# A change to a kernel

A Trainium2 kernel in Tile for eight cores. Each change is traced through the code before it is run; then its result is given, and at the end why.

## The inputs

From the reference program:

~~~python
D_MODEL = 1024
BATCH = 1
SEQ = 1024
DEPTH = 1
EPS = 1e-6
A_HEAD_DIM = 64
A_HEADS_PER_GROUP = 4
A_GROUPS = ((128, 1), (512, 4), (2048, 16))
A_HEADS = A_HEADS_PER_GROUP * len(A_GROUPS)
A_WIDTH = A_HEADS * A_HEAD_DIM
A_OUT = A_HEADS_PER_GROUP * A_HEAD_DIM
A_ROT_DIM = A_HEAD_DIM // 4
A_ROPE_THETA = 500000.0
B_HEADS = 8
B_NOPE = 64
B_ROPE = 32
B_QK = B_NOPE + B_ROPE
B_V = 64
B_Q_RANK = 512
B_KV_RANK = 256
B_ROPE_THETA = 10000.0
B_BLOCK = 128
B_OUT = B_HEADS * B_V
D_FF = 4 * D_MODEL
IN_A = 3 * A_WIDTH
IN_B = B_Q_RANK + B_KV_RANK + B_ROPE
IN_G = 2 * D_MODEL
IN_TOTAL = IN_A + IN_B + IN_G
kernel_name = "hybrid_dilated_swa_mla_block"
_drawn_inputs = setup_float32
def setup_float32(seed: int = 0) -> dict:
    key = jax.random.key(0)
    ks = jax.random.split(key, 18)
    f = jnp.float32
    def w(k, shape):
        return jax.random.normal(k, shape, f) * (shape[0] ** -0.5)
    def gain(k, n):
        return 1.0 + 0.05 * jax.random.normal(k, (n,), f)
    return {
        "x": jax.random.normal(ks[0], (BATCH, SEQ, D_MODEL), f),
        "norm_mix_pre": gain(ks[1], D_MODEL),
        "w_in": w(ks[2], (D_MODEL, IN_TOTAL)),
        "b_gate": 0.02 * jax.random.normal(ks[3], (IN_G,), f),
        "mla_q_norm": gain(ks[4], B_Q_RANK),
        "mla_w_uq": w(ks[5], (B_Q_RANK, B_HEADS * B_QK)),
        "mla_kv_norm": gain(ks[6], B_KV_RANK),
        "mla_w_ukv": w(ks[7], (B_KV_RANK, B_HEADS * (B_NOPE + B_V))),
        "w_o_a": w(ks[8], (A_OUT, D_MODEL)),
        "w_o_b": w(ks[9], (B_OUT, D_MODEL)),
        "w_out": w(ks[10], (D_MODEL, D_MODEL)),
        "norm_mix_post": gain(ks[11], D_MODEL),
        "norm_mlp_pre": gain(ks[12], D_MODEL),
        "w_ff1": w(ks[13], (D_MODEL, D_FF)),
        "w_ff2": w(ks[14], (D_FF, D_MODEL)),
        "norm_mlp_post": gain(ks[15], D_MODEL),
    }
def setup_float32(seed=0):
    import zlib
    import numpy as np
    out = dict(_drawn_inputs(seed))
    spreads = {}
    factors = {'b_gate': 8.0}
    for name, (base, spread) in spreads.items():
        noise = np.random.default_rng([zlib.crc32(name.encode()), seed]).standard_normal(out[name].shape)
        drawn = base * np.exp(spread * noise) if base else spread * noise
        out[name] = __import__('jax').numpy.asarray(drawn.astype(out[name].dtype))
    for name, factor in factors.items():
        out[name] = (out[name] * factor).astype(out[name].dtype)
    return out
def setup_inputs():
    return {k: jnp.asarray(v).astype(jnp.bfloat16) for k, v in setup_float32(0).items()}
~~~

## The kernel

This version passes the check below.

~~~python
import ml_dtypes
import numpy as np
from contextlib import ExitStack
import concourse.bass as bass
import concourse.tile as tile
from concourse import mybir
from concourse.kernels.custom_comms.operand import DstId, remote_transfer
from concourse.libnrt import PhysicalAddress, get_dma_mask_from_physical, logical_to_physical_core_id
from concourse.masks import make_identity
F32 = mybir.dt.float32
BF16 = mybir.dt.bfloat16
ACT = mybir.ActivationFunctionType
ALU = mybir.AluOpType
AX = mybir.AxisListType
P = 128
NC = 8
EPS = 1e-6
ALL = ("core_a", "core_b", "hbm")
NEG = -1.0e30
GROUPS = [list(range(NC))]
WIN = (0, 24, 56, 80)
QS = [min(max(16 * b - 8, 0), 96) for b in range(8)]
def input_shard_spec() -> dict[str, tuple]:
    return {
        "mla_w_uq": (None, ALL),
        "mla_w_ukv": (None, ALL),
        "w_ff1": (None, "hbm"),
        "w_ff2": ("hbm", None),
    }
def _tables():
    tok = np.arange(1024, dtype=np.float64)
    fa = 500000.0 ** (-(np.arange(8) * 2.0 / 16))
    fb = 10000.0 ** (-(np.arange(16) * 2.0 / 32))
    aa = (tok[:, None].astype(np.float32) * fa.astype(np.float32)[None]).astype(np.float64)
    ab = (tok[:, None].astype(np.float32) * fb.astype(np.float32)[None]).astype(np.float64)
    cs = np.concatenate(
        [np.cos(aa), np.sin(aa), 0.125 * np.cos(aa), 0.125 * np.sin(aa), np.cos(ab), np.sin(ab)], axis=1
    )
    cs = cs.reshape(128, 8, 64).transpose(1, 0, 2).astype(np.float32)
    order = (np.arange(128)[None, :] * 8 + np.arange(8)[:, None]).reshape(-1)
    sc = 96.0 ** -0.5
    ct = np.cos(ab[order]).T * sc
    st = np.sin(ab[order]).T * sc
    qt = np.concatenate([ct, ct, st, st], axis=0)
    masks = np.zeros((8, 128, 1408), np.float32)
    i = np.arange(128)
    r = np.arange(8)
    for c in range(8):
        t = 8 * i + c
        m0 = np.full((128, 8, 48), NEG)
        for j in range(4):
            ks = 8 * (WIN[j] + np.arange(48))[None, :] + r[:, None]
            tq = t[32 * j : 32 * j + 32]
            m0[32 * j : 32 * j + 32] = np.where(np.abs(tq[:, None, None] - ks[None]) <= 64, 0.0, NEG)
        masks[c, :, 0:384] = m0.reshape(128, 384)
        sub = 2 * i + c // 4
        k1 = 2 * i[:, None] + np.array([c // 4, 1 - c // 4])[None, :]
        masks[c, :, 384:640] = np.where(np.abs(sub[:, None, None] - k1.T[None]) <= 64, 0.0, NEG).reshape(128, 256)
        same = np.where((i[:, None] % 2) == (i[None, :] % 2), 0.0, NEG)
        masks[c, :, 640:768] = same
        for b in range(8):
            k0 = 8 * (16 * b + i % 16) + i // 16
            masks[c, :, 768 + 32 * b : 800 + 32 * b] = np.where(np.abs(k0[:, None] - t[None, QS[b] : QS[b] + 32]) <= 64, 0.0, NEG)
        masks[c, :, 1024:1280] = np.where(np.abs(k1[:, :, None] - sub[None, None, :]) <= 64, 0.0, NEG).reshape(128, 256)
        masks[c, :, 1280:1408] = same
    return cs, qt.astype(ml_dtypes.bfloat16), masks.astype(ml_dtypes.bfloat16)
def kernel(tc: tile.TileContext, ins: dict, outs: list) -> None:
    nc = tc.nc
    cs_np, qt_np, mk_np = _tables()
    cs_d = nc.inline_tensor(cs_np, name="rope_rows")
    qt_d = nc.inline_tensor(qt_np, name="rope_cols")
    mk_d = nc.inline_tensor(mk_np, name="band_masks")
    with ExitStack() as es:
        const = es.enter_context(tc.sbuf_pool(name="const", bufs=1))
        wp = es.enter_context(tc.sbuf_pool(name="wp", bufs=7))
        mm = es.enter_context(tc.psum_pool(name="mm", bufs=4))
        big = es.enter_context(tc.psum_pool(name="big", bufs=2))
        at = const
        def mm_tile(shape, dt=F32):
            return mm.tile(shape, dt, name="mm", tag="mm")
        def big_tile():
            return big.tile([P, 1024], F32, name="big", tag="big")
        def bc(ap, shape):
            return ap.to_broadcast(shape)
        warm = const.tile([P, 1], F32, name="warm")
        nc.vector.memset(warm[:], 0.0)
        nc.scalar.activation(warm[:], warm[:], ACT.Exp)
        es.enter_context(tc.manual_schedule(engines={mybir.EngineType.PE, mybir.EngineType.SP}))
        g_pre = const.tile([P, 8], BF16, name="g_pre")
        nc.scalar.dma_start(out=g_pre[:], in_=ins["norm_mix_pre"][:].rearrange("(p k) -> p k", k=8))
        SYNC = mybir.DependencyInfo(mybir.DependencyClass.Sync, mybir.DependencyReason.DATA)
        NOSYNC = mybir.DependencyInfo(mybir.DependencyClass.NoSync, mybir.DependencyReason.DATA)
        queue = []
        def wload(out, in_, after=None):
            d = nc.sync.dma_start(out=out, in_=in_)
            if len(queue) >= 3:
                tc.add_manual_dep(d.ins, queue[-3].ins.name, SYNC, reason="keep few weight loads in flight")
            if after is not None:
                tc.add_manual_dep(d.ins, after.ins.name, SYNC, reason="let the exchange go first")
            queue.append(d)
        win = ins["w_in"][:].rearrange("(p k) n -> p k n", k=8)
        def load_w(cols, src=win, after=None):
            t = wp.tile([P, 8, 512], BF16, name="w", tag="w")
            o = 0
            for a, b in cols:
                kk = 4 if b - a == 512 else 8
                for k in range(0, 8, kk):
                    wload(t[:, k : k + kk, o : o + b - a], src[:, k : k + kk, a:b], after)
                o += b - a
            return t
        def load_rows(src, lo, nk):
            t = wp.tile([P, 4, 1024], BF16, name="w", tag="w")
            for k in range(0, nk, 2):
                wload(t[:, k : k + 2, :], src.rearrange("(k p) n -> p k n", p=P)[:, lo + k : lo + k + 2, :])
            return t
        w_qc = wp.tile([P, 8, 512], BF16, name="w", tag="w")
        wload(w_qc[:, 0:2, :], win[:, 0:2, 2304:2816])
        pid = nc.sync.partition_id()
        x_sb = const.tile([P, 1024], BF16, name="x_sb")
        nc.sync.dma_start(out=x_sb[:], in_=ins["x"][0].rearrange("(i c) d -> i c d", c=NC)[:, bass.ds(pid, 1), :].squeeze(1))
        wload(w_qc[:, 2:5, :], win[:, 2:5, 2304:2816])
        wload(w_qc[:, 5:8, :], win[:, 5:8, 2304:2816])
        cs = const.tile([P, 64], F32, name="cs")
        nc.sync.dma_start(out=cs[:], in_=cs_d[bass.ds(pid, 1), :, :].squeeze(0))
        w_kv = load_w([(2816, 3104)])
        w_k = load_w([(768, 1280)])
        uq = const.tile([P, 4, 128], BF16, name="uq")
        ukv = const.tile([P, 2, 128], BF16, name="ukv")
        gq = const.tile([P, 4], BF16, name="gq")
        gkv = const.tile([P, 2], BF16, name="gkv")
        qtab = const.tile([P, 1024], BF16, name="qtab")
        with nc.allow_non_contiguous_dma(reason="small gains"):
            nc.sync.dma_start(out=uq[:, :, 0:96], in_=ins["mla_w_uq"][:].rearrange("(k p) n -> p k n", p=P))
            nc.sync.dma_start(out=ukv[:], in_=ins["mla_w_ukv"][:].rearrange("(k p) n -> p k n", p=P))
            nc.sync.dma_start(out=gq[:], in_=ins["mla_q_norm"][:].rearrange("(k p) -> p k", p=P))
            nc.sync.dma_start(out=gkv[:], in_=ins["mla_kv_norm"][:].rearrange("(k p) -> p k", p=P))
        nc.sync.dma_start(out=qtab[64:128, :], in_=qt_d[:, :])
        ident = const.tile([P, P], BF16, name="ident")
        make_identity(nc, ident[:])
        send_c = at.tile([P, 2, P], BF16, name="send_c")
        send_pe = at.tile([P, P], BF16, name="send_pe")
        send_q = at.tile([P, 4, P], BF16, name="send_q")
        send_k = at.tile([65, 8, P], BF16, name="send_k")
        send_v = [at.tile([P, 256], BF16, name=f"send_v{g}") for g in range(2)]
        kT = at.tile([97, 1024], BF16, name="kT")
        nc.vector.memset(kT[96:97, :], 1.0)
        k2a = at.tile([65, 4, P], BF16, name="k2a")
        v2 = at.tile([P, 4, P], BF16, name="v2")
        nc.vector.memset(v2[:, :, 64:128], 1.0)
        v1a = at.tile([P, 2, 4, P], BF16, name="v1a")
        nc.vector.memset(v1a[:, :, :, 64:128], 1.0)
        ones = const.tile([P, P], BF16, name="ones")
        nc.vector.memset(ones[:], 1.0)
        vb = at.tile([P, 8, 65], BF16, name="vb")
        nc.vector.memset(vb[:, :, 64:65], 1.0)
        pairs = const.tile([P, P], F32, name="pairs")
        for a in range(2):
            nc.vector.tensor_copy(pairs[:, 64 * a : 64 * a + 64], ident[:, 0:64])
            pairs_op = nc.vector.tensor_tensor(pairs[:, 64 * a : 64 * a + 64], pairs[:, 64 * a : 64 * a + 64], ident[:, 64:128], ALU.add)
        mhalf = const.tile([P, 1], F32, name="mhalf")
        nc.vector.memset(mhalf[:], -0.5)
        mone = const.tile([P, 1], F32, name="mone")
        nc.vector.memset(mone[:], -1.0)
        junk = const.tile([P, 1024], BF16, name="junk")
        def mean_sq(src, n, name, acc=None, scale=None, after=None):
            s = acc if acc is not None else const.tile([P, 1], F32, name=name)[:]
            w = src.shape[-1]
            op = nc.scalar.activation(junk[:, 0:w], src, ACT.Square, scale=n**-0.5 if scale is None else scale, accum_out=s)
            if after is not None:
                tc.add_manual_dep(op.ins, after.ins.name, NOSYNC, reason="the chunks first")
            return s
        def rpow(ms, name, eps):
            r = const.tile([P, 1], F32, name=name)
            t = const.tile([P, 1], F32, name=name + "_t")
            nc.gpsimd.tensor_scalar(t[:], ms, eps, None, ALU.add)
            nc.gpsimd.tensor_tensor(r[:], t[:], mhalf[:], ALU.pow)
            return r
        zeros = const.tile([P, 512], BF16, name="zeros")
        nc.gpsimd.memset(zeros[:], 0.0)
        def spin(n):
            pw = mm_tile([P, 512])
            for _ in range(n):
                nc.tensor.matmul(pw[:], lhsT=zeros[:, 0:P], rhs=zeros[:], start=True, stop=True)
        xr = const.tile([P, 8, P], BF16, name="xr")
        xT = const.tile([P, 8, P], BF16, name="xT")
        xs = const.tile([P, 1024], BF16, name="xs")
        def x_T(dst, src, b):
            pT = mm_tile([P, 4, P], BF16)
            for k in range(4):
                nc.tensor.transpose(pT[:, k, :], src[:, 4 * b + k :: 8], ident[:])
            return nc.vector.tensor_tensor(dst[:, 4 * b : 4 * b + 4, :], pT[:], bc(g_pre[:, 4 * b : 4 * b + 4].unsqueeze(2), [P, 4, P]), ALU.mult)
        spin(5)
        x_T(xr, x_sb, 0)
        xr_done = x_T(xr, x_sb, 1)
        msx = const.tile([P, 1], F32, name="msx")
        nc.gpsimd.tensor_scalar(msx[:], mean_sq(x_sb[:], 1024.0, "ssq_x"), EPS, None, ALU.add)
        rx = const.tile([P, 1], F32, name="rx")
        nc.gpsimd.tensor_tensor(rx[:], msx[:], mhalf[:], ALU.pow)
        eps_x = const.tile([P, 1], F32, name="eps_x")
        nc.gpsimd.tensor_scalar(eps_x[:], msx[:], EPS, None, ALU.mult)
        nc.gpsimd.tensor_scalar(cs[:, 32:64], cs[:, 32:64], rx[:], None, ALU.mult)
        xs_op = nc.vector.tensor_scalar(xs[:], x_sb[:], rx[:], None, ALU.mult)
        tc.add_manual_dep(xs_op.ins, xr_done.ins.name, NOSYNC, reason="the latents' chunks first")
        fillers = []
        def fill(n):
            while n > 0 and fillers:
                try:
                    next(fillers[0])
                    n -= 1
                except StopIteration:
                    fillers.pop(0)
        def finish(g):
            while g in fillers:
                fill(1)
        def queue_fill(g):
            fillers.append(g)
            return g
        def proj_steps(w, n, done):
            ps = mm_tile([P, 512])
            for k in range(8):
                nc.tensor.matmul(ps[:, 0:n], lhsT=xT[:, k, :], rhs=w[:, k, 0:n], start=(k == 0), stop=(k == 7))
                if k == 7:
                    done(ps)
                yield
        def proj(w, n):
            got = []
            for _ in proj_steps(w, n, got.append):
                pass
            return got[0]
        rt1 = at.tile([P, 128], F32, name="rt1")
        rt2 = at.tile([P, 128], F32, name="rt2")
        def rope(dst, src, heads, half, c_off, s_off):
            x4 = src.rearrange("p h (two f) -> p h two f", two=2)
            cc = bc(cs[:, c_off : c_off + half].unsqueeze(1).unsqueeze(1), [P, heads, 2, half])
            ss = bc(cs[:, s_off : s_off + half].unsqueeze(1).unsqueeze(1), [P, heads, 2, half])
            n = heads * 2 * half
            t1 = rt1[:, 0:n].rearrange("p (h two f) -> p h two f", two=2, f=half)
            t2 = rt2[:, 0:n].rearrange("p (h two f) -> p h two f", two=2, f=half)
            nc.vector.tensor_tensor(t1, x4, cc, ALU.mult)
            nc.vector.tensor_tensor(t2, x4, ss, ALU.mult)
            nc.vector.tensor_tensor(dst[:, :, 0:half], t1[:, :, 0, :], t2[:, :, 1, :], ALU.subtract)
            nc.vector.tensor_tensor(dst[:, :, half : 2 * half], t1[:, :, 1, :], t2[:, :, 0, :], ALU.add)
        ps = mm_tile([P, 512])
        for k in range(8):
            nc.tensor.matmul(ps[:], lhsT=xr[:, k, :], rhs=w_qc[:, k, :], start=(k == 0), stop=(k == 7))
            if k == 1:
                spin(2)
            if k in (4, 7):
                x_T(xT, xs, k // 5)
        rq = rpow(mean_sq(ps[:], 512.0, "ssq_q"), "rq", eps_x[:])
        qc = at.tile([P, 512], BF16, name="qc")
        nc.vector.tensor_scalar(qc[:], ps[:], rq[:], None, ALU.mult)
        ps = mm_tile([P, 512])
        for k in range(8):
            nc.tensor.matmul(ps[:, 0:288], lhsT=xr[:, k, :], rhs=w_kv[:, k, 0:288], start=(k == 0), stop=(k == 7))
        rkv = rpow(mean_sq(ps[:, 0:256], 256.0, "ssq_kv"), "rkv", eps_x[:])
        kvc = at.tile([P, 288], BF16, name="kvc")
        rope(kvc[:, 256:288].unsqueeze(1), ps[:, 256:288].unsqueeze(1), 1, 16, 32, 48)
        kv_op = nc.vector.tensor_scalar(kvc[:, 0:256], ps[:, 0:256], rkv[:], None, ALU.mult)
        kps = []
        ksteps = proj_steps(w_k, 512, kps.append)
        pT = mm_tile([P, 8, P], BF16)
        for k in range(4):
            nc.tensor.transpose(pT[:, k, :], qc[:, 128 * k : 128 * k + 128], ident[:])
        q_op = nc.vector.tensor_copy(send_q[:], pT[:, 0:4, :])
        tc.add_manual_dep(kv_op.ins, q_op.ins.name, NOSYNC, reason="the queries' latents first")
        for _ in range(4):
            next(ksteps)
        pK = mm_tile([P, 8, P], BF16)
        for k in range(2):
            nc.tensor.transpose(pK[:, k, :], kvc[:, 128 * k : 128 * k + 128], ident[:])
        nc.tensor.transpose(pK[64:96, 2, :], kvc[:, 256:288], ident[:])
        nc.vector.tensor_copy(send_c[:], pK[:, 0:2, :])
        ready = nc.vector.tensor_copy(send_pe[64:96, :], pK[64:96, 2, :])
        w_v = load_w([(1536, 2048)], after=ready)
        w_q0 = load_w([(0, 512)])
        w_2 = load_w([(512, 768), (1280, 1536)])
        masks = const.tile([P, 1408], BF16, name="masks")
        nc.sync.dma_start(out=masks[:], in_=mk_d[bass.ds(pid, 1), :, :].squeeze(0))
        w_v2 = load_w([(2048, 2304)])
        brow = const.tile([16, P], BF16, name="brow")
        nc.sync.dma_start(out=brow[:], in_=ins["b_gate"][:].rearrange("(n p) -> n p", p=P))
        w_g = [load_w([(3104 + 512 * j, 3616 + 512 * j)]) for j in range(4)]
        w_oa = load_rows(ins["w_o_a"][:], 0, 2)
        w_ob = load_rows(ins["w_o_b"][:], 0, 4)
        g_mp = const.tile([P, 1024], BF16, name="g_mp")
        nc.sync.dma_start(out=g_mp[:], in_=ins["norm_mix_post"][:].partition_broadcast(P))
        g_fp = const.tile([P, 512], BF16, name="g_fp")
        for hf in range(2):
            nc.sync.dma_start(out=g_fp[64 * hf : 64 * hf + 64, :], in_=ins["norm_mlp_post"][512 * hf : 512 * hf + 512].partition_broadcast(64))
        g_fpre = const.tile([P, 8], BF16, name="g_fpre")
        with nc.allow_non_contiguous_dma(reason="small gains"):
            nc.sync.dma_start(out=g_fpre[:], in_=ins["norm_mlp_pre"][:].rearrange("(k p) -> p k", p=P))
        w_out = [load_rows(ins["w_out"][:], 4 * j, 4) for j in range(2)]
        wf1 = ins["w_ff1"][:].rearrange("(k p) n -> p k n", p=P)
        w_f1 = [load_w([(512 * j, 512 * j + 512)], src=wf1) for j in range(4)]
        w_f2 = [load_rows(ins["w_ff2"][:], 4 * j, 4) for j in range(4)]
        def qk_rows(ps, lo, n, scale, name, coff):
            h = n // 64
            t = at.tile([P, n], BF16, name=name)
            nc.scalar.activation(t[:], ps[:, lo : lo + n], ACT.Copy, scale=scale)
            rope(t[:].rearrange("p (h e) -> p h e", e=64)[:, :, 0:16], ps[:, lo : lo + n].rearrange("p (h e) -> p h e", e=64)[:, :, 0:16], h, 8, coff, coff + 8)
            return t
        def heads_T(dst, s):
            pT = mm_tile([P, 8, P], BF16)
            n = s.shape[-1] // P
            for k in range(n):
                nc.tensor.transpose(pT[:, k, :], s[:, P * k : P * k + P], ident[:])
            nc.vector.tensor_copy(dst[0:64, 0 : 2 * n : 2, :], pT[0:64, 0:n, :])
            nc.vector.tensor_copy(dst[0:64, 1 : 2 * n : 2, :], pT[64:128, 0:n, :])
        def gather(dst, src, sem):
            inc = cc.remote_dma_broadcast_einops(dst[:].rearrange("p r s t -> p r (s t)"), src[:].rearrange("p s t -> p (s t)"), remote_sem=sem, repeat="R p f -> S p R f")
            cc.wait_inc(sem, inc, acquire=[dst[:]])
            return cc.triggers[-1]
        qa = at.tile([65, 12, P], BF16, name="qa")
        rows = {}
        def fill_q0(ps):
            rows["q0"] = qk_rows(ps, 0, 512, 0.125, "q01", 16)
        def fill_2(ps):
            rows["q2"] = qk_rows(ps, 0, 256, 0.125, "q2", 16)
            rows["k2"] = qk_rows(ps, 256, 256, 1.0, "k2", 0)
        def fill_v2(ps):
            nc.scalar.activation(v2[:, :, 0:64], ps[:, 0:256].rearrange("p (h e) -> p h e", e=64), ACT.Copy)
        gates = at.tile([P, 16, P], BF16, name="gates")
        bg = const.tile([P, 16], F32, name="bg")
        def gate_steps(j):
            if j == 0:
                pb = mm_tile([P, 16], BF16)
                nc.tensor.transpose(pb[:], brow[:], ident[0:16, 0:16])
                nc.vector.tensor_scalar(bg[:], pb[:], 0.5, None, ALU.mult)
            ps = mm_tile([P, 4, P])
            for m in range(4):
                for k in range(8):
                    nc.tensor.matmul(ps[:, m, :], lhsT=w_g[j][:, k, P * m : P * m + P], rhs=xT[:, k, :], start=(k == 0), stop=(k == 7))
                    if k == 3:
                        yield
                if m == 3:
                    for q in range(4):
                        n = 4 * j + q
                        nc.scalar.activation(gates[:, n, :], ps[:, q, :], ACT.Tanh, scale=0.5, bias=bg[:, n : n + 1])
                yield
        ev_c = at.tile([P, 8, 2, P], BF16, name="ev_c")
        ev_q = at.tile([P, 8, 4, P], BF16, name="ev_q", tag="evq")
        ev_k = at.tile([64, 8, 4, P], BF16, name="ev_k", tag="t16")
        ev_v = at.tile([P, 8, 256], BF16, name="ev_v", tag="t8")
        k1p = at.tile([65, 4, P], BF16, name="k1p")
        v1p = at.tile([P, 256], BF16, name="v1p")
        v0a = at.tile([P, 8, 4, P], BF16, name="v0a")
        for _ in ksteps:
            pass
        kT_pe = kT[64:96, :].rearrange("p (r t) -> p r t", t=P)
        ctx = ExitStack()
        cc = ctx.enter_context(tc.collective(replica_groups=GROUPS, shared_outs=[ev_c[:], kT_pe, ev_q[:], ev_k[:], ev_v[:], k1p[0:64], v1p[:]], sems=7))
        gather(ev_q, send_q, cc.sems[0])
        gather(ev_c, send_c, cc.sems[1])
        inc = cc.remote_dma_broadcast_einops(kT_pe, send_pe[64:96, :], remote_sem=cc.sems[2], repeat="R p f -> S p R f")
        cc.wait_inc(cc.sems[2], inc, acquire=[kT_pe])
        def gather_kv(after):
            inc = cc.remote_dma_broadcast_einops(ev_k[:].rearrange("p r s t -> p r (s t)"), send_k[0:64, 0:4, :].rearrange("p s t -> p (s t)"), remote_sem=cc.sems[3], repeat="R p f -> S p R f")
            tc.add_manual_dep(cc.triggers[-1].ins, after.ins.name, SYNC, reason="weights go first")
            cc.wait_inc(cc.sems[3], inc, acquire=[ev_k[:]])
            inc = cc.remote_dma_broadcast_einops(
                ev_v[:].rearrange_multi_partition("(r q) b f -> r q b f", r=8),
                send_v[0][:].rearrange_multi_partition("(b q) f -> b q f", b=8),
                remote_sem=cc.sems[4],
                repeat="R b q f -> S R q b f",
            )
            tc.add_manual_dep(cc.triggers[-1].ins, after.ins.name, SYNC, reason="weights go first")
            cc.wait_inc(cc.sems[4], inc, acquire=[ev_v[:]])
            for arm in tc.SwitchCoreId([mybir.EngineType.Pool], n=128):
                to = logical_to_physical_core_id(arm.logical ^ 4, 0, trn_type="TRN2")
                pa = PhysicalAddress.from_phys(to)
                mask = get_dma_mask_from_physical(arm.pa.phys, to)
                for sem, src, dst in ((cc.sems[5], send_k[0:64, 4:8, :].rearrange("p s t -> p (s t)"), k1p[0:64].rearrange("p s t -> p (s t)")), (cc.sems[6], send_v[1][:], v1p[:])):
                    cc.remote_dma_fused([remote_transfer(dst_ids=[DstId(rid=pa.rid, pnc=pa.pnc)], dma_engine_mask=mask, remote_sem=sem.sem, src=src, dst=dst)])
                for sem, dst in ((cc.sems[5], k1p[0:64]), (cc.sems[6], v1p[:])):
                    cc.wait_inc(sem, bin(mask).count("1"), acquire=[dst], expected_ns=3000)
        k01 = qk_rows(kps[0], 0, 512, 1.0, "k01", 0)
        spin(2)
        heads_T(send_k, k01)
        spin(2)
        g1_ = nc.vector.tensor_tensor(uq[:, :, 0:96], uq[:, :, 0:96], bc(gq[:].unsqueeze(2), [P, 4, 96]), ALU.mult)
        nc.vector.tensor_scalar(uq[:, :, 96:112], uq[:, :, 80:96], -1.0, None, ALU.mult)
        nc.vector.tensor_copy(uq[:, :, 112:128], uq[:, :, 64:80])
        g2_ = nc.vector.tensor_tensor(ukv[:], ukv[:], bc(gkv[:].unsqueeze(2), [P, 2, P]), ALU.mult)
        for g in (g1_, g2_):
            tc.add_manual_dep(g.ins, ready.ins.name, mybir.DependencyInfo(mybir.DependencyClass.NoSync, mybir.DependencyReason.DATA), reason="latents first")
        qT = at.tile([97, 1024], BF16, name="qT")
        rp = at.tile([P, 512], BF16, name="rp")
        for hf in range(2):
            sl = slice(512 * hf, 512 * hf + 512)
            if hf:
                ps = mm_tile([P, 512])
                for k in range(2):
                    for h2 in range(2):
                        nc.tensor.matmul(ps[64 * h2 : 64 * h2 + 64, :], lhsT=ukv[:, k, 0:64], rhs=ev_c[:, 4 * h2 : 4 * h2 + 4, k, :], start=(k == 0), stop=(k == 1))
                for h2 in range(2):
                    nc.scalar.activation(kT[0:64, 512 * h2 : 512 * h2 + 512], ps[64 * h2 : 64 * h2 + 64, :], ACT.Copy)
            ps = mm_tile([P, 512])
            for k in range(4):
                nc.tensor.matmul(ps[:], lhsT=uq[:, k, :], rhs=ev_q[:, 4 * hf : 4 * hf + 4, k, :], start=(k == 0), stop=(k == 3))
            nc.scalar.activation(qT[0:64, sl], ps[0:64, :], ACT.Copy, scale=96.0 ** -0.5)
            nc.vector.tensor_tensor(rp[64:128, :], ps[64:128, :], qtab[64:128, sl], ALU.mult)
            nc.vector.tensor_tensor(qT[64:96, sl], rp[64:96, :], rp[96:128, :], ALU.add)
        queue_fill(proj_steps(w_q0, 512, fill_q0))
        queue_fill(proj_steps(w_2, 512, fill_2))
        queue_fill(proj_steps(w_v2, 256, fill_v2))
        for j in range(4):
            queue_fill(gate_steps(j))
        zm = at.tile([P, 8], BF16, name="zm")
        pta = at.tile([P, 8, 1024], BF16, name="pta")
        pt = [pta[:, 4 * hf : 4 * hf + 4, :].rearrange("p a (b q) -> p (a b) q", b=2) for hf in range(2)]
        om = at.tile([P, 8, 64], BF16, name="om")
        rl = at.tile([P, 8], F32, name="rl")
        def mla_s(t):
            sp = big_tile()
            for n in range(2):
                nc.tensor.matmul(sp[:, 512 * n : 512 * n + 512], lhsT=qT[0:96, P * t : P * t + P], rhs=kT[0:96, 512 * n : 512 * n + 512], start=True, stop=True)
            return nc.vector.tensor_reduce(zm[:, t : t + 1], sp[:], axis=AX.X, op=ALU.max, negate=True)
        def mla_max(hf):
            ps = mm_tile([P, 4, P])
            for t in range(4):
                nc.tensor.matmul(ps[96:97, t, :], lhsT=zm[:, 4 * hf + t : 4 * hf + t + 1], rhs=ident[:], start=True, stop=True)
            row = ps[96:97, :, :].rearrange("p a b -> p (a b)")
            if hf == 0:
                nc.scalar.activation(qT[96:97, 0:512], row, ACT.Copy)
            else:
                nc.vector.tensor_copy(qT[96:97, 512:1024], row)
        def mla_st(hf, kt):
            ps = mm_tile([P, 512])
            nc.tensor.matmul(ps[:], lhsT=kT[:, P * kt : P * kt + P], rhs=qT[:, 512 * hf : 512 * hf + 512], start=True, stop=True)
            nc.scalar.activation(pt[hf][:, kt, :], ps[:], ACT.Exp)
        def mla_pv(hf, t, po):
            for kt in range(8):
                nc.tensor.matmul(po[:, t, 0:65], lhsT=pt[hf][:, kt, P * t : P * t + P], rhs=vb[:, kt, :], start=(kt == 0), stop=(kt == 7))
        def mla_norm(hf, po):
            nc.vector.reciprocal(rl[:, 4 * hf : 4 * hf + 4], po[:, :, 64:65].squeeze(2))
            nc.vector.tensor_tensor(om[:, 4 * hf : 4 * hf + 4, :], po[:, :, 0:64], bc(rl[:, 4 * hf : 4 * hf + 4].unsqueeze(2), [P, 4, 64]), ALU.mult)
        def mla_st2(hf, kt):
            ps = big_tile()
            for b in range(2):
                nc.tensor.matmul(ps[:, 512 * b : 512 * b + 512], lhsT=kT[:, P * (kt + b) : P * (kt + b) + P], rhs=qT[:, 512 * hf : 512 * hf + 512], start=True, stop=True)
            nc.scalar.activation(pt[hf][:, kt : kt + 2, :].rearrange("p a b -> p (a b)"), ps[:], ACT.Exp)
        mla_s(0)
        mla_s(1)
        ps = mm_tile([P, 8, 64])
        for q in range(8):
            for k in range(2):
                nc.tensor.matmul(ps[:, q, :], lhsT=ev_c[:, q, k, :], rhs=ukv[:, k, 64:128], start=(k == 0), stop=(k == 1))
        nc.scalar.activation(vb[:, :, 0:64], ps[:], ACT.Copy)
        vps = []
        vsteps = proj_steps(w_v, 512, vps.append)
        for t in (2, 3):
            for _ in range(4):
                next(vsteps)
            mla_s(t)
        for g in range(2):
            nc.scalar.activation(send_v[g][:], vps[0][:, 256 * g : 256 * g + 256], ACT.Copy)
        nc.vector.tensor_copy(v1a[:, 0, :, 0:64], send_v[1][:].rearrange("p (h e) -> p h e", e=64))
        k0a = at.tile([65, 4, 8, P], BF16, name="k0a", tag="evq")
        for keys in (send_k[64:65, 4:8, :], k1p[64:65], k2a[64:65], k0a[64:65]):
            one = nc.gpsimd.memset(keys, 1.0)
            tc.add_manual_dep(one.ins, ready.ins.name, NOSYNC, reason="latents first")
        fill(3)
        mla_max(0)
        fill(3)
        for i in range(4):
            last = mla_s(4 + i)
            if i == 1:
                gather_kv(last)
                ctx.close()
            mla_st(0, 2 * i)
            mla_st(0, 2 * i + 1)
            fill(1)
        fill(2)
        mla_max(1)
        fill(4)
        po = mm_tile([P, 4, P])
        for i in range(4):
            mla_st2(1, 2 * i)
            mla_pv(0, i, po)
            fill(1)
        mla_norm(0, po)
        fill(3)
        po = mm_tile([P, 4, P])
        for i in range(4):
            mla_pv(1, i, po)
        mla_norm(1, po)
        while "k2" not in rows:
            fill(1)
        heads_T(qa[:, 0:8, :], rows["q0"])
        pT = mm_tile([64, 8, P], BF16)
        for t in range(8):
            nc.tensor.transpose(pT[:, t, :], om[:, t, :], ident[:])
        ot = at.tile([64, 8, P], BF16, name="ot")
        nc.vector.tensor_copy(ot[:], pT[:])
        og = at.tile([64, 8, P], BF16, name="og")
        with tc.collective(replica_groups=GROUPS, shared_outs=[og[:]], sems=1) as cc:
            inc = cc.remote_dma_broadcast_einops(og[:], ot[:], remote_sem=cc.sems[0], rearrange="R p S f -> S p R f")
            cc.wait_inc(cc.sems[0], inc, acquire=[og[:]])
        fill(6)
        heads_T(qa[:, 8:12, :], rows["q2"])
        heads_T(k2a, rows["k2"])
        v0ones = nc.gpsimd.memset(v0a[:, :, :, 64:128], 1.0)
        tc.add_manual_dep(v0ones.ins, last.ins.name, NOSYNC, reason="latents first")
        for h in range(4):
            nc.vector.tensor_copy(k0a[0:64, h, :, :].rearrange("p b (r q) -> p b r q", r=8), ev_k[:, :, h, :].rearrange("p r (b q) -> p b r q", b=8))
        k1 = [send_k[:, 4:8, :], k1p]
        vcopies = [nc.vector.tensor_copy(v1a[:, 1, :, 0:64], v1p[:].rearrange("p (h e) -> p h e", e=64))]
        for n in range(2):
            vcopies.append(nc.vector.tensor_copy(v0a[:, 4 * n : 4 * n + 4, :, 0:64], ev_v[:, 4 * n : 4 * n + 4, :].rearrange("p b (h e) -> p b h e", e=64)))
        mx = at.tile([P, 4], F32, name="mx")
        sj = at.tile([P, 2, 2, 384], BF16, name="sj")
        mxb = at.tile([P, 4], BF16, name="mxb")
        sps = []
        order = {}
        def dil_s(h):
            sp = big_tile()
            sps.append(sp)
            for j in range(4):
                nc.tensor.matmul(sp[32 * j : 32 * j + 32, 0:384], lhsT=qa[0:64, h, 32 * j : 32 * j + 32], rhs=ev_k[:, :, h, WIN[j] : WIN[j] + 48], start=True, stop=True)
            for t in range(2):
                nc.tensor.matmul(sp[:, 512 + P * t : 640 + P * t], lhsT=qa[0:64, 4 + h, :], rhs=k1[t][0:64, h, :], start=True, stop=True)
            nc.tensor.matmul(sp[:, 768:896], lhsT=qa[0:64, 8 + h, :], rhs=k2a[0:64, h, :], start=True, stop=True)
            red = nc.vector.tensor_tensor_reduce(
                sj[:, h % 2, :, :],
                sp[:].rearrange("p (b f) -> p b f", b=2)[:, :, 0:384],
                masks[:, 0:768].rearrange("p (b f) -> p b f", b=2),
                1.0, -3.0e38, ALU.add, ALU.max, mx[:, h : h + 1],
            )
            if h == 0:
                for v in vcopies:
                    tc.add_manual_dep(red.ins, v.ins.name, NOSYNC, reason="values first")
            if h:
                tc.add_manual_dep(red.ins, order["diag", h - 1].ins.name, NOSYNC, reason="heads in turn")
            order["diag", h] = nc.vector.tensor_scalar(mxb[:, h : h + 1], mx[:, h : h + 1], -1.0, None, ALU.mult)
        def dil_row(h):
            row = sps[h][64:65, 896:1024]
            nc.tensor.matmul(row, lhsT=mxb[:, h : h + 1], rhs=ident[:], start=True, stop=True)
            nc.scalar.activation(qa[64:65, h::4, :], bc(row.unsqueeze(1), [1, 3, P]), ACT.Copy)
        pod = [mm_tile([P, 2, P]) for _ in range(2)]
        oaT = at.tile([P, 2, P], BF16, name="oaT")
        pds = []
        def dil_st(h):
            pd = at.tile([P, 640], BF16, name="pd", tag="pd", bufs=3)
            ps = big_tile()
            for b in range(8):
                nc.tensor.matmul(ps[:, 32 * b : 32 * b + 32], lhsT=k0a[:, h, b, :], rhs=qa[:, h, QS[b] : QS[b] + 32], start=(b == 0), stop=False)
            for t in range(2):
                nc.tensor.matmul(ps[:, 256 + P * t : 384 + P * t], lhsT=k1[t][:, h, :], rhs=qa[:, 4 + h, :], start=False, stop=(t == 1))
            nc.tensor.matmul(ps[:, 512:640], lhsT=k2a[:, h, :], rhs=qa[:, 8 + h, :], start=True, stop=True)
            order["dve", h] = nc.vector.tensor_tensor(ps[:, 0:640], ps[:, 0:640], masks[:, 768:1408], ALU.add)
            order["act", h] = nc.scalar.activation(pd[:], ps[:, 0:640], ACT.Exp)
            pds.append(pd)
        def dil_pv(h):
            pd = pds[h]
            out = pod[h // 2][:, h % 2, :]
            for t in range(2):
                nc.tensor.matmul(out, lhsT=v1a[:, t, h, :], rhs=pd[:, 256 + P * t : 384 + P * t], start=(t == 0), stop=False)
            nc.tensor.matmul(out, lhsT=v2[:, h, :], rhs=pd[:, 512:640], start=False, stop=False)
            for b in range(8):
                nc.tensor.matmul(out[:, QS[b] : QS[b] + 32], lhsT=v0a[:, b, h, :], rhs=pd[:, 32 * b : 32 * b + 32], start=False, stop=(b == 7))
        def dil_norm(h):
            pair, j = h // 2, h % 2
            rd = at.tile([64, P], F32, name="rd", tag="rd", bufs=2)
            nc.vector.reciprocal(rd[:], pod[pair][64:128, j, :])
            order["norm", h] = nc.vector.tensor_tensor(oaT[64 * j : 64 * j + 64, pair, :], pod[pair][0:64, j, :], rd[:], ALU.mult)
        obT = at.tile([P, 4, P], BF16, name="obT")
        m1 = at.tile([P, 8, P], BF16, name="m1")
        mixT = at.tile([P, 8, P], BF16, name="mixT")
        def mla_out(b):
            ps = mm_tile([P, 4, P])
            for m in range(4):
                for k in range(4):
                    n = P * (4 * b + m)
                    nc.tensor.matmul(ps[:, m, :], lhsT=w_ob[:, k, n : n + P], rhs=obT[:, k, :], start=(k == 0), stop=(k == 3))
            return nc.vector.scalar_tensor_tensor(m1[:, 4 * b : 4 * b + 4, :], gates[:, 8 + 4 * b : 12 + 4 * b, :], 1.0, ps[:], ALU.add, ALU.mult)
        dil_s(0)
        dil_s(1)
        fill(5)
        dil_row(0)
        fill(3)
        dil_row(1)
        dil_st(0)
        fill(2)
        dil_s(2)
        fill(2)
        dil_st(1)
        fill(2)
        dil_pv(0)
        dil_norm(0)
        dil_row(2)
        fill(3)
        dil_s(3)
        dil_st(2)
        fill(4)
        dil_pv(1)
        dil_norm(1)
        dil_row(3)
        fill(3)
        dil_st(3)
        dil_pv(2)
        dil_norm(2)
        ob0 = nc.vector.tensor_copy(obT[0:64, :, :], og[:, 0::2, :])
        ob1 = nc.scalar.activation(obT[64:128, :, :], og[:, 1::2, :], ACT.Copy)
        tc.add_manual_dep(ob0.ins, order["dve", 2].ins.name, NOSYNC, reason="after the dilated scores")
        tc.add_manual_dep(ob1.ins, order["act", 2].ins.name, NOSYNC, reason="after the dilated scores")
        fill(99)
        mla_out(0)
        dil_pv(3)
        dil_norm(3)
        late = mla_out(1)
        oas = [mm_tile([P, 4, P]) for _ in range(2)]
        for k, b in ((0, 0), (0, 1), (1, 0), (1, 1)):
            for m in range(4):
                n = P * (4 * b + m)
                nc.tensor.matmul(oas[b][:, m, :], lhsT=w_oa[:, k, n : n + P], rhs=oaT[:, k, :], start=(k == 0 and m == 0), stop=(k == 1 and m == 3))
        before = order["norm", 3]
        for b in range(2):
            if b:
                tc.add_manual_dep(late.ins, before.ins.name, NOSYNC, reason="parts in turn")
                before = late
            for m in (0, 2):
                n = 4 * b + m
                part = mixT[:, n : n + 2, :]
                one = nc.vector.scalar_tensor_tensor(part, gates[:, n : n + 2, :], 1.0, oas[b][:, m : m + 2, :], ALU.add, ALU.mult)
                if b + m:
                    tc.add_manual_dep(one.ins, before.ins.name, NOSYNC, reason="parts in turn")
                before = nc.vector.tensor_tensor(part, part, m1[:, n : n + 2, :], ALU.add)
        ssy = const.tile([P, 2], F32, name="ssy")
        yg = const.tile([P, 1024], F32, name="yg", tag="t8")
        h1 = const.tile([P, 1024], BF16, name="h1")
        pys = [mm_tile([P, 512]) for n in range(2)]
        for b in range(2):
            for n in range(2):
                for k in range(4 * b, 4 * b + 4):
                    nc.tensor.matmul(pys[n][:], lhsT=mixT[:, k, :], rhs=w_out[b][:, k - 4 * b, 512 * n : 512 * n + 512], start=(k == 0), stop=(k == 7))
        for n in range(2):
            sl = slice(512 * n, 512 * n + 512)
            py = pys[n]
            mean_sq(py[:], 1024.0, "", acc=ssy[:, n : n + 1])
            nc.vector.tensor_tensor(yg[:, sl], py[:], g_mp[:, sl], ALU.mult)
        sy = const.tile([P, 1], F32, name="sy")
        nc.gpsimd.tensor_scalar(sy[:], ssy[:, 1:2], ssy[:, 0:1], 4 * EPS, ALU.add, ALU.add)
        ry = const.tile([P, 1], F32, name="ry")
        ry_op = nc.gpsimd.tensor_tensor(ry[:], sy[:], mhalf[:], ALU.pow)
        hT = const.tile([P, 8, P], BF16, name="hT")
        g32 = const.tile([P, 8], F32, name="g32")
        g32_op = nc.gpsimd.tensor_copy(g32[:], g_fpre[:])
        tc.add_manual_dep(g32_op.ins, ry_op.ins.name, NOSYNC, reason="keeps the exchange's queue free")
        spin(6)
        pieces = ((0, 1), (1, 1), (2, 2), (4, 2), (6, 2))
        for lo, w in pieces:
            sl = slice(P * lo, P * lo + P * w)
            nc.vector.scalar_tensor_tensor(h1[:, sl], yg[:, sl], ry[:], x_sb[:, sl], ALU.mult, ALU.add)
        def h_chunks():
            def piece(lo, w):
                pT = mm_tile([P, 2, P], BF16)
                for k in range(w):
                    nc.tensor.transpose(pT[:, k, :], h1[:, P * (lo + k) : P * (lo + k + 1)], ident[:])
                for k in range(w):
                    c = lo + k
                    order["hT"] = nc.scalar.activation(hT[:, c, :], pT[:, k, :], ACT.Copy, scale=g32[:, c : c + 1])
            piece(*pieces[0])
            for n, (lo, w) in enumerate(pieces):
                if n + 1 < len(pieces):
                    piece(*pieces[n + 1])
                yield from range(lo, lo + w)
        mh = const.tile([P, 1], F32, name="mh")
        rm = const.tile([P, 2], F32, name="rm")
        rh2s, m2 = rm[:, 0:1], rm[:, 1:2]
        sets = tuple((32 * t, 32) for t in range(4))
        set_scale = [const.tile([P, 2], F32, name=f"set_scale{t}") for t in range(4)]
        h1r = [const.tile([P, 8 * rows], BF16, name=f"h1r{t}") for t, (lo, rows) in enumerate(sets)]
        g_fq = const.tile([P, 256], BF16, name="g_fq")
        quads = const.tile([P, P], F32, name="quads")
        def row_norm():
            nc.gpsimd.tensor_scalar(mh[:], mean_sq(h1[:], 1024.0, "ssq_h", after=order["hT"]), EPS, None, ALU.add)
            nc.gpsimd.tensor_tensor(m2, mh[:], mh[:], ALU.mult)
            nc.gpsimd.tensor_tensor(rh2s, mh[:], mone[:], ALU.pow)
            last = nc.gpsimd.tensor_scalar(rh2s, rh2s, 1.0 / 32.0, None, ALU.mult)
            for q in range(4):
                part = slice(32 * q, 32 * q + 32)
                h = 64 * (q // 2)
                one = nc.gpsimd.tensor_tensor(quads[:, part], pairs[:, 0:32], pairs[:, 32:64], ALU.add)
                tc.add_manual_dep(one.ins, last.ins.name, NOSYNC, reason="later")
                one = nc.gpsimd.tensor_copy(g_fq[part, :], g_fp[h : h + 32, 256 * (q % 2) : 256 * (q % 2) + 256])
                tc.add_manual_dep(one.ins, last.ins.name, NOSYNC, reason="later")
            for t, (lo, rows) in enumerate(sets):
                tok = slice(lo, lo + rows)
                w = 8 * rows
                for q in range(P // rows):
                    part = slice(rows * q, rows * q + rows)
                    nc.vector.tensor_copy(set_scale[t][part, :], rm[tok, :])
                    nc.vector.tensor_copy(h1r[t][part, :], h1[tok, w * q : w * q + w])
        def pair_send(cc, sem, dst, src):
            for arm in tc.SwitchCoreId([mybir.EngineType.Pool], n=128):
                to = logical_to_physical_core_id(arm.logical ^ 1, 0, trn_type="TRN2")
                pa = PhysicalAddress.from_phys(to)
                cc.remote_dma_fused(
                    [
                        remote_transfer(
                            dst_ids=[DstId(rid=pa.rid, pnc=pa.pnc)],
                            dma_engine_mask=get_dma_mask_from_physical(arm.pa.phys, to),
                            remote_sem=sem.sem,
                            src=src,
                            dst=dst,
                        )
                    ]
                )
        hP = const.tile([P, 8, P], BF16, name="hP")
        fP = const.tile([P, 1024], BF16, name="fP")
        fS = const.tile([P, 1024], BF16, name="fS")
        ffa = const.tile([P, 2, 16, P], BF16, name="ffa", tag="t16")
        ff = [ffa[:, s, :, :] for s in range(2)]
        def ff1(s, js, src, chunks=None):
            ps = [mm_tile([P, 4, P]) for _ in js]
            for k in chunks or range(8):
                for n, j in enumerate(js):
                    for m in range(4):
                        nc.tensor.matmul(ps[n][:, m, :], lhsT=w_f1[j][:, k, P * m : P * m + P], rhs=src[:, k, :], start=(k == 0 and m == 0), stop=(k == 7 and m == 3))
            for n, j in enumerate(js):
                rl_ = const.tile([P, 4, P], BF16, name="relu", tag="relu", bufs=2)
                nc.scalar.activation(rl_[:], ps[n][:], ACT.Relu)
                nc.vector.tensor_tensor(ff[s][:, 4 * j : 4 * j + 4, :], rl_[:], rl_[:], ALU.mult)
        every = pta
        cc = es.enter_context(tc.collective(replica_groups=GROUPS, shared_outs=[hP[:], fP[:], every[:]], sems=6))
        if True:
            ff1(0, (0, 1), hT, h_chunks())
            pair_send(cc, cc.sems[0], hP[:].rearrange("p k t -> p (k t)"), hT[:].rearrange("p k t -> p (k t)"))
            cc.wait_inc(cc.sems[0], 16, acquire=[hP[:]], expected_ns=3000)
            row_norm()
            ff1(0, (2,), hT)
            for j in range(4):
                ff1(1, (j,), hP)
            ff1(0, (3,), hT)
            for n in range(2):
                sl = slice(512 * n, 512 * n + 512)
                pp = mm_tile([P, 512])
                for m in range(16):
                    nc.tensor.matmul(pp[:], lhsT=ff[1][:, m, :], rhs=w_f2[m // 4][:, m % 4, sl], start=(m == 0), stop=(m == 15))
                if n == 0:
                    nc.vector.tensor_copy(fS[:, sl], pp[:])
                else:
                    nc.scalar.activation(fS[:, sl], pp[:], ACT.Copy)
            pair_send(cc, cc.sems[1], fP[:], fS[:])
            cc.wait_inc(cc.sems[1], 16, acquire=[fP[:]], expected_ns=3000)
        tiles = [every[:, :, 256 * t : 256 * t + 256] for t in range(4)]
        pfs = [mm_tile([P, 8 * rows]) for lo, rows in sets]
        ssfs, fgs = [], []
        def own_mm(t, lhsT, rhs, **kw):
            lo, rows = sets[t]
            w = 8 * rows
            for q in range(P // rows):
                nc.tensor.matmul(pfs[t][rows * q : rows * q + rows, :], lhsT=lhsT[:, lo : lo + rows], rhs=rhs[:, w * q : w * q + w], tile_position=(0, rows * q), **kw)
        def own_ff2(t, ms):
            for m in ms:
                own_mm(t, ff[0][:, m, :], w_f2[m // 4][:, m % 4, :], start=(m == 0), stop=False)
        def own_sum(t):
            own_mm(t, ident, fP, start=False, stop=True)
            ssfs.append(mean_sq(pfs[t][:], 1024.0, f"ssf{t}", scale=set_scale[t][:, 0:1]))
        def own_send(t):
            w = 8 * sets[t][1]
            pt_ = mm_tile([P, 1])
            nc.tensor.matmul(pt_[:], lhsT=quads[:], rhs=ssfs[t], start=True, stop=True)
            sa = const.tile([P, 1], F32, name=f"sa{t}")
            sa_op = nc.vector.tensor_scalar(sa[:], pt_[:], EPS, set_scale[t][:, 1:2], ALU.add, ALU.mult)
            ra = const.tile([P, 1], F32, name=f"ra{t}")
            nc.gpsimd.tensor_tensor(ra[:], sa[:], mhalf[:], ALU.pow)
            fg = const.tile([P, w], F32, name=f"fg{t}")
            fg_op = nc.vector.tensor_tensor(fg[:], pfs[t][:], g_fq[:], ALU.mult)
            tc.add_manual_dep(fg_op.ins, sa_op.ins.name, NOSYNC, reason="the root's chain first")
            nc.vector.scalar_tensor_tensor(tiles[t][:, 0, :], fg[:], ra[:], h1r[t][:], ALU.mult, ALU.add)
            for arm in tc.SwitchCoreId([mybir.EngineType.Pool], n=256):
                rank = arm.logical % NC
                first = arm.logical - rank
                phys = [logical_to_physical_core_id(first + q, arm.node_id_4, trn_type="TRN2") for q in range(NC)]
                masks_to_0 = [get_dma_mask_from_physical(q, phys[0]) for q in phys]
                pa = PhysicalAddress.from_phys(phys[0])
                if rank:
                    cc.remote_dma_fused(
                        [
                            remote_transfer(
                                dst_ids=[DstId(rid=pa.rid, pnc=pa.pnc)],
                                dma_engine_mask=masks_to_0[rank],
                                remote_sem=cc.sems[2 + t].sem,
                                src=tiles[t][:, 0, :],
                                dst=tiles[t][:, rank, :],
                            )
                        ]
                    )
                else:
                    inc = sum(bin(q).count("1") for q in masks_to_0[1:])
                    cc.wait_inc(cc.sems[2 + t], inc, acquire=[tiles[t][:, 1:8, :]], expected_ns=3000)
        for t in range(4):
            own_ff2(t, range(8))
            if t:
                own_send(t - 1)
            own_ff2(t, range(8, 16))
            own_sum(t)
        own_send(3)
        orow = outs[0][0].rearrange("(i r) d -> i r d", r=8)
        for place in tc.Switch({mybir.EngineType.SP: pid}, NC):
            if place:
                continue
            for t, (lo, rows) in enumerate(sets):
                for q in range(4):
                    nc.sync.dma_start(out=orow[lo : lo + rows, :, 256 * q : 256 * q + 256], in_=tiles[t][32 * q : 32 * q + 32, :, :])
~~~

## The check

Each version is built for the chip and then run in the instruction-level simulator with its race detector on. The run must end, and the outputs must be finite and agree with the reference within bounds. A version can fail by a data race, a semaphore race, a deadlock, NaN or inf, wrong values, a read of memory that it has not written, or a refusal by the build. The simulator fills memory that was never written with NaN and refuses most reads of bytes that still belong to an earlier tile. Tile gives a tile its slot at its first write; tiles of one tag take their slots in the order in which the code first writes them, while other ready work may be reordered; a deadlock over slots is found when the kernel is built.

## Change 1, to the kernel above

~~~diff
--- before.py
+++ after.py
@@ -537,7 +537,7 @@
         def dil_row(h):
             row = sps[h][64:65, 896:1024]
             nc.tensor.matmul(row, lhsT=mxb[:, h : h + 1], rhs=ident[:], start=True, stop=True)
-            nc.scalar.activation(qa[64:65, h::4, :], bc(row.unsqueeze(1), [1, 3, P]), ACT.Copy)
+            nc.gpsimd.tensor_copy(qa[64:65, h::4, :], bc(row.unsqueeze(1), [1, 3, P]))
         pod = [mm_tile([P, 2, P]) for _ in range(2)]
         oaT = at.tile([P, 2, P], BF16, name="oaT")
         pds = []
@@ -563,7 +563,10 @@
         def dil_norm(h):
             pair, j = h // 2, h % 2
             rd = at.tile([64, P], F32, name="rd", tag="rd", bufs=2)
-            nc.vector.reciprocal(rd[:], pod[pair][64:128, j, :])
+            if h < 3:
+                nc.gpsimd.tensor_tensor(rd[:], pod[pair][64:128, j, :], bc(mone[0:64, :], [64, P]), ALU.pow)
+            else:
+                nc.vector.reciprocal(rd[:], pod[pair][64:128, j, :])
             order["norm", h] = nc.vector.tensor_tensor(oaT[64 * j : 64 * j + 64, pair, :], pod[pair][0:64, j, :], rd[:], ALU.mult)
         obT = at.tile([P, 4, P], BF16, name="obT")
         m1 = at.tile([P, 8, P], BF16, name="m1")
@@ -596,15 +599,13 @@
         fill(4)
         dil_pv(1)
         dil_norm(1)
+        ob0 = nc.vector.tensor_copy(obT[0:64, :, :], og[:, 0::2, :])
+        ob1 = nc.scalar.activation(obT[64:128, :, :], og[:, 1::2, :], ACT.Copy)
         dil_row(3)
         fill(3)
         dil_st(3)
         dil_pv(2)
         dil_norm(2)
-        ob0 = nc.vector.tensor_copy(obT[0:64, :, :], og[:, 0::2, :])
-        ob1 = nc.scalar.activation(obT[64:128, :, :], og[:, 1::2, :], ACT.Copy)
-        tc.add_manual_dep(ob0.ins, order["dve", 2].ins.name, NOSYNC, reason="after the dilated scores")
-        tc.add_manual_dep(ob1.ins, order["act", 2].ins.name, NOSYNC, reason="after the dilated scores")
         fill(99)
         mla_out(0)
         dil_pv(3)
~~~

### Trace

1. The hunks in order.
   - `dil_row`: the copy of `row = sps[h][64:65, 896:1024]` into `qa[64:65, h::4, :]` moves from `nc.scalar.activation` to `nc.gpsimd.tensor_copy`. It touches the `big` PSUM tag and partition 64 of `qa`.
   - `dil_norm`: for h of 0, 1 and 2, `rd` comes from `nc.gpsimd.tensor_tensor(..., ALU.pow)` with `pod[pair][64:128, j, :]` and a broadcast of `mone[0:64, :]`; h = 3 keeps `nc.vector.reciprocal`. It touches the `mm` PSUM tag and the `rd` tag with two slots.
   - Main sequence: `ob0` and `ob1` move from after `dil_norm(2)` to after `dil_norm(1)`, and their two manual dependencies go. They touch `og` and `obT`.

2. Where does the new source in `dil_row` live? `sps.append(sp)` stores `sp = big_tile()`, and `big_tile` returns `big.tile([P, 1024], F32, ...)` with `big = es.enter_context(tc.psum_pool(name="big", bufs=2))`. Each tile is 4096 bytes per partition, two PSUM banks. Columns 896 to 1023 are bytes 3584 to 4095, in the second bank. The operand is therefore PSUM. The destination `qa` is `at.tile([65, 12, P], BF16, ...)` from `const`, which is SBUF.

3. May the Pool engine read it? The Trainium skill's PSUM page states that GpSimd cannot touch PSUM at all, with no read and no write port, and that any GpSimd op with a PSUM operand fails the compiler back end's verifier. The call names `nc.gpsimd` explicitly, so no engine choice by Tile can redirect it; only `nc.any` ops are routed. First trip, h = 0: `dil_row(0)` after `fill(5)` issues it at once. Trips 1, 2 and 3 repeat it. There is no condition around the line, so all four instructions are in the program.

4. Does the shape hide another issue? `qa[64:65, h::4, :]` picks indices h, h+4, h+8, giving [1, 3, 128]; `bc(row.unsqueeze(1), [1, 3, P])` gives [1, 3, 128]. Shapes agree, and partition 64 begins both sides. Only the memory space is at fault.

5. `dil_norm`: `pod = [mm_tile([P, 2, P]) for _ in range(2)]`, and `mm` is `tc.psum_pool(name="mm", bufs=4)`. So `pod[pair][64:128, j, :]` is also PSUM, read by `nc.gpsimd.tensor_tensor` for h = 0 (pair 0, j 0), h = 1 (pair 0, j 1) and h = 2 (pair 1, j 0). The same prohibition applies three more times. The second input is [64, 128] broadcast from `mone`, written by `nc.vector.memset(mone[:], -1.0)` well before; x to the power -1 is the intended reciprocal, so arithmetic is sound. Output `rd` is [64, 128] F32 in SBUF. At h = 2 the third `rd` takes the slot of h = 0, whose last reader is `order["norm", 0]`; that reader precedes it and depends on nothing later, so no slot cycle appears.

6. The moved copies: is `og` filled by then? `cc.wait_inc(cc.sems[0], inc, acquire=[og[:]])` stands in the collective block after `ot`, before `dil_s(0)`, so the acquire still precedes both reads. `og` is [64, 8, 128]; `og[:, 0::2, :]` is [64, 4, 128], matching `obT[0:64, :, :]`; the odd half matches `obT[64:128, :, :]`. `obT = at.tile(...)` is declared before the sequence runs, and its first reader, `mla_out(0)`, still follows `fill(99)`.

7. The removed dependencies are `NOSYNC` edges on `order["dve", 2]` and `order["act", 2]`, with the reason "after the dilated scores". They carry no semaphore wait for data. The data edges from `og` to `obT` and from `obT` to the matmuls are tracked from accesses. Both order entries already exist after `dil_st(2)`, which precedes the new place, so no key is missing; removing the edges leaves only placement freedom.

8. Weighing: steps 6 and 7 close on the earlier `wait_inc` and on the unchanged order before `mla_out(0)`. Steps 3 and 5 find seven Pool instructions with a PSUM source, with no condition on data or schedule. A refusal of an illegal operand comes when the kernel is built, before any value or race can be seen. The forecast is that the build refuses the kernel, first at the `nc.gpsimd.tensor_copy` in `dil_row(0)`.

Verdict before the run: the build refuses it (chance of passing: 3 in 100).

### Result

The version was refused by the build.

~~~text
ValueError: I-1291 (InstTensorCopy): ins[0], tensor 'big_1245', is in PSUM, which the Pool engine (nc.gpsimd) cannot read or write, and the compiler refuses it. Issue this instruction on nc.vector or nc.scalar, or give it a tensor in SBUF
~~~

## Trying a fix

Steps 3 and 5 found this. I-1291 is `dil_row`'s `nc.gpsimd.tensor_copy`; its ins[0], 'big_1245', is `row` in PSUM. The `pow` on `pod` repeats the slip. VectorE must read both, leaving Pool an SBUF `rd` for the power.

~~~diff
--- before.py
+++ after.py
@@ -538,5 +538,5 @@
             row = sps[h][64:65, 896:1024]
             nc.tensor.matmul(row, lhsT=mxb[:, h : h + 1], rhs=ident[:], start=True, stop=True)
-            nc.gpsimd.tensor_copy(qa[64:65, h::4, :], bc(row.unsqueeze(1), [1, 3, P]))
+            nc.vector.tensor_copy(qa[64:65, h::4, :], bc(row.unsqueeze(1), [1, 3, P]))
         pod = [mm_tile([P, 2, P]) for _ in range(2)]
         oaT = at.tile([P, 2, P], BF16, name="oaT")
@@ -565,5 +565,6 @@
             rd = at.tile([64, P], F32, name="rd", tag="rd", bufs=2)
             if h < 3:
-                nc.gpsimd.tensor_tensor(rd[:], pod[pair][64:128, j, :], bc(mone[0:64, :], [64, P]), ALU.pow)
+                nc.vector.tensor_copy(rd[:], pod[pair][64:128, j, :])
+                nc.gpsimd.tensor_tensor(rd[:], rd[:], bc(mone[0:64, :], [64, P]), ALU.pow)
             else:
                 nc.vector.reciprocal(rd[:], pod[pair][64:128, j, :])
~~~

Every PSUM read of the change now sits on VectorE, and Pool sees only `rd` and `mone` in SBUF on partitions 0 to 63. No tile or slot is added. The copy, power and multiply on `rd` form a tracked chain. New risks are the broadcast second operand of the Pool power and the earlier `ob0` and `ob1`, which still acquire `og`. Both look smaller than the closed fault. Chance of passing: 88 in 100.

The patched version passed the check.

The patched version passed, never run on a chip, so the build accepts the program with no PSUM operand left on Pool. The patch cures the fault. It gives up `dil_row`'s move to Pool, which goes to `nc.vector`, and adds a VectorE copy before each of three Pool powers in `dil_norm`. The message shows that the `dil_row` hunk is needed. The `dil_norm` hunk was not tested apart from it, and its need rests on the rule. The try's "VectorE must read both" is too strict: by the message and the rule, ScalarE may read PSUM too.

## Why change 1 failed

The rule is that GpSimd may neither read nor write PSUM, stated by the message and by the PSUM page of the Trainium skill. A call that names `nc.gpsimd` leaves Tile no engine to choose. Before the change, `nc.scalar.activation` and `nc.vector.reciprocal` read these tiles, and both engines may read PSUM. The build stopped before it reported the same slip in `dil_norm`.

On a chip. The build refuses this version, so no program exists and nothing reaches a chip.

The trace in hindsight. Step 3 decided it: PSUM source, explicit Pool engine. The deciding steps 2, 3 and 5 hold. Recounted: four calls of `dil_row` and three of `dil_norm` with h below 3 give the seven instructions of step 8. The second fault, in step 5, is real by the same rule though the message does not reach it; the patched version has neither fault. The pass also agrees with steps 6 and 7, since the moved `ob0` and `ob1` stay there without their two manual dependencies, and with step 5's reading of `pow` with -1 as a reciprocal.

To carry over. When an instruction is moved to `nc.gpsimd`, trace every operand back through its slices and helper functions to the pool that made it, and expect the build to refuse any that comes from a PSUM pool.
